# A change to a kernel

A Trainium2 kernel in Tile. Each change is traced through the code before it is run; then its result is given, and at the end why.

## The inputs

From the reference program:

~~~python
D_MODEL = 1024
BATCH = 1
SEQ = 256
DEPTH = 2
HEAD_DIM = 64
ROT_DIM = HEAD_DIM // 4
ROPE_THETA = 500000.0
BLOCK_Q = 128
NORM_EPS = 1e-6
N_EVEN = (DEPTH + 1) // 2
N_ODD = DEPTH // 2
A_HEADS = 8
A_KV_HEADS = 2
IDX_HEADS = 8
IDX_DIM = 32
IDX_ROT = IDX_DIM // 4
TOPK_MAX = 256
B_HEADS = 8
DILATED_PATTERNS = ((128, 1), (512, 4), (2048, 16))
EVEN_SPLITS = (A_HEADS * HEAD_DIM, A_KV_HEADS * HEAD_DIM, A_KV_HEADS * HEAD_DIM,
               IDX_HEADS * IDX_DIM, IDX_DIM, IDX_HEADS,
               B_HEADS * HEAD_DIM, B_HEADS * HEAD_DIM, B_HEADS * HEAD_DIM)
EVEN_IN = sum(EVEN_SPLITS)
EVEN_MIX = (A_HEADS + B_HEADS) * HEAD_DIM
C_HEADS = 8
C_NOPE = 64
C_ROPE = 32
C_V = 64
Q_LORA = 256
KV_LORA = 128
D_RNN = 512
RG_BLOCKS = 8
RG_BW = D_RNN // RG_BLOCKS
CONV_W = 4
RG_C = 8.0
ODD_SPLITS = (Q_LORA, KV_LORA, C_ROPE, D_RNN, D_RNN)
ODD_IN = sum(ODD_SPLITS)
ODD_MIX = C_HEADS * C_V + D_RNN
D_FF = 3584
N_EXPERTS = 8
TOP_K = 2
D_FF_EXPERT = 3584
~~~

The reference program's inputs, by name, type and shape:

~~~text
x: float32 [1, 256, 1024]
ev_norm_mix: float32 [1, 1024]
ev_w_in: float32 [1, 1024, 2600]
ev_w_out: float32 [1, 1024, 1024]
ev_norm_ffn: float32 [1, 1024]
ffn_w_gate: float32 [1, 1024, 3584]
ffn_w_up: float32 [1, 1024, 3584]
ffn_w_down: float32 [1, 3584, 1024]
od_norm_mix: float32 [1, 1024]
od_w_in: float32 [1, 1024, 1440]
mla_q_norm: float32 [1, 256]
mla_w_uq: float32 [1, 256, 768]
mla_kv_norm: float32 [1, 128]
mla_w_ukv: float32 [1, 128, 1024]
rg_conv_w: float32 [1, 4, 512]
rg_conv_b: float32 [1, 512]
rg_w_a: float32 [1, 8, 64, 64]
rg_b_a: float32 [1, 512]
rg_w_x: float32 [1, 8, 64, 64]
rg_b_x: float32 [1, 512]
rg_lambda: float32 [1, 512]
od_w_out: float32 [1, 1024, 1024]
od_norm_ffn: float32 [1, 1024]
moe_router: float32 [1, 1024, 8]
moe_w_gate: float32 [1, 8, 1024, 3584]
moe_w_up: float32 [1, 8, 1024, 3584]
moe_w_down: float32 [1, 8, 3584, 1024]
final_norm: float32 [1024]
~~~

## The kernel

This version passes the check below. Parts that the changes do not touch are left out, as marked.

~~~python
from contextlib import ExitStack
import numpy as np
import concourse.bass as bass
import concourse.tile as tile
from concourse import mybir
F32 = mybir.dt.float32
F32R = mybir.dt.float32r
BF16 = mybir.dt.bfloat16
I32 = mybir.dt.int32
AF = mybir.ActivationFunctionType
ALU = mybir.AluOpType
AXX = mybir.AxisListType.X
PSUM = bass.MemoryType.PSUM
P = 128
S = 256
NT = 2
D = 1024
KD = 8
FF = 3584
NC = 7
NE = 8
CAP = 128
EPS = 1e-6
NEG = -1e30
PICKED = -3e38
TOPK = 64
AHEAD = 3
# ... lines 28 to 34 stand in the diff
CE = {}
_o = 0
for _n, _w in (("ccA", 32), ("ssA", 32), ("ccI", 16), ("ssI", 16), ("cnt", 384), ("cb", 256)):
    CE[_n] = (_o, _o + _w)
    _o += _w
CE_W = _o
CB = {}
_o = 0
for _n, _w in (("idb", 128), ("tri", 128), ("mB", 256), ("low", 128), ("ones", 128)):
# ... lines 44 to 49 stand in the diff
               ("cbias", 4), ("ba", 4), ("bx", 4), ("lam", 4), ("rt", 64)):
    SV[_n] = (_o, _o + _w)
    _o += _w
SV_W = _o
def trunk(tc, I, out):
    nc = tc.nc
    ctx = ExitStack()
# ... lines 57 to 66 stand in the diff
        nc.sync.dma_start(cf, I["cf"])
        sv = glob.tile([P, SV_W], F32, name="sv")
        nc.sync.dma_start(xs[:, :, 512:1024], I["x"][1])
        nc.sync.dma_start(sv, I["sv"])
        cb = glob.tile([P, CB_W], BF16, name="cb")
        def c_f(n):
            return cf[:, CF[n][0]:CF[n][1]]
        def c_b(n):
            return cb[:, CB[n][0]:CB[n][1]]
        def c_s(n):
            return sv[:, SV[n][0]:SV[n][1]]
        idn = c_f("idn")
        sq = glob.tile([P, 512], BF16, name="sq")
        ones = glob.tile([P, P], F32, name="ones")
# ... lines 81 to 83 left out
        def pstile(w=512):
            return ps.tile([P, 512], F32, name="pst", tag="pst")[:, :w]
        def load(src, w, parts=1):
            t = rawp.tile([P, 4096], F32, name="raw", tag="raw")
            n = w // parts
            for i in range(0, w, n):
                nc.sync.dma_start(t[:, i:i + n], src[:, i:i + n])
            return t
        def behind(ins, prev):
            tc.add_manual_dep(ins.ins, prev.ins.name,
                              mybir.DependencyInfo(mybir.DependencyClass.NoSync, mybir.DependencyReason.DATA),
                              reason="order")
            return ins
        def carve(*shapes):
            t = rawp.tile([P, 4096], F32, name="raw", tag="raw")
            o, r = 0, []
            for sh in shapes:
                n = int(np.prod(sh))
                a = t[:, o:o + n]
                o += n
                names = "abcd"[:len(sh)]
                if len(sh) > 1:
                    a = a.rearrange(f"p ({' '.join(names)}) -> p {' '.join(names)}",
# ... lines 107 to 146 stand in the diff
                r = self.ready.pop(0)
                assert r[0].shape[-1] == w
                return r
        ws = Stream()
        for n, w in (("w_idx", 592), ("w_qa", 1024), ("w_kva", 1024), ("w_qb", 1024), ("w_kb", 1024), ("w_vb", 1024)):
            ws.chunk(I[n], [w] * (2 if n == "w_kva" else 4), 4 if n in ("w_idx", "w_qa") else 1)
        for n in range(2):
            ws.chunk(I["w_eo"][n], [1024] * 4)
        for c in range(NC + 1):
            if c < NC:
                ws.chunk(I["f_gu"][2 * c], [1024] * 4)
                ws.chunk(I["f_gu"][2 * c + 1], [1024] * 4)
            if c > 0:
                ws.chunk(I["f_d"][c - 1], [1024] * 4)
        ws.chunk(I["w_c"], [832] * 4)
        ws.chunk(I["w_xr"], [1024] * 4)
        ws.chunk(I["w_uqkv"], [768, 768, 1024])
# ... lines 164 to 175 stand in the diff
            for o, a, b, st, sp in group:
                ins.append(nc.tensor.matmul(o, a[0], b[0], start=st, stop=False))
                ins.append(nc.tensor.matmul(o, a[w], b[1 - w], start=False, stop=False))
            for o, a, b, st, sp in group:
                ins.append(nc.tensor.matmul(o, a[1 - w], b[w], start=False, stop=sp))
            if prev is not None:
                for i in ins:
                    behind(i, prev)
            return ins[-1]
# ... lines 185 to 204 left out
        def trans_split(src, ks, gain, H, L):
            for k0 in range(ks.start, ks.stop, 2):
                n = min(2, ks.stop - k0)
                pt = pstile().rearrange("p (k t) -> p k t", k=2)
                for k in range(n):
                    for tt in range(NT):
                        last = nc.tensor.transpose(pt[:, k, tt * P:(tt + 1) * P], src(k0 + k, tt), idn)
# ... lines 212 to 223 left out
        class Norm:
            def __init__(self, gain, pool=None, fp=None):
                self.gain, self.fp = gain, fp
                self.ss = tiny.tile([P, 2, NT], F32, name="ss", tag="ss")
                if fp is None:
                    self.H = pool.tile([P, KD, S], F32R, name="hTH", tag="hTH")
                    self.L = pool.tile([P, KD, S], F32R, name="hTL", tag="hTL")
            def half(self, n, squares=True):
                ks = range(4 * n, 4 * n + 4)
                def src(k, tt):
                    return xs[:, tt, k * P:(k + 1) * P]
                if self.fp is None:
                    last = trans_split(src, ks, self.gain, self.H, self.L)
                else:
                    for k in range(ks.start, ks.stop, 2):
                        pt = pstile().rearrange("p (k t) -> p k t", k=2)
                        for i in range(2):
                            for tt in range(NT):
                                last = nc.tensor.transpose(pt[:, i, tt * P:(tt + 1) * P], src(k + i, tt), idn)
# ... lines 243 to 249 left out
            def squares(self, n, prev=None):
                for tt in range(NT):
                    i = sumsq(xs[:, tt, n * 512:(n + 1) * 512], sq, self.ss[:, n, tt:tt + 1])
                    if prev is not None:
                        behind(i, prev)
# ... lines 255 to 316 left out
            def __init__(self, b, qT, kT, masks, va, cnt, o, pool, pairs=False):
                self.b, self.ns, self.w = b, b + 1, (b + 1) * P
                self.qT, self.kT, self.masks, self.va, self.cnt = qT, kT, masks, va, cnt
                self.o, self.pool, self.pairs = o, pool, pairs
            def scores(self):
                w = self.w
                sc = pb.tile([P, 2, 512], F32, name="pbt", tag="pbt")
# ... lines 324 to 333 left out
            def turn(self):
                self.pT = self.pool.tile([P, 2, 4, P], F32, name="pT", tag="pT")
                for st in range(self.ns):
                    tp = pstile().rearrange("p (h q) -> p h q", h=4)
                    for h in range(4):
                        nc.tensor.transpose(tp[:, h, :], self.e[:, h, st * P:(st + 1) * P], idn)
                    if self.cnt is None:
                        self.copy = nc.scalar.activation(self.pT[:, st], tp, AF.Copy)
                    else:
                        j = self.b + st
                        m = self.cnt[:, None, j * P:(j + 1) * P].to_broadcast([P, 4, P])
                        nc.vector.tensor_tensor(self.pT[:, st], tp, m, op=ALU.mult)
# ... lines 346 to 351 left out
                rc = tiny.tile([P, 4], F32, name="rc", tag="rc")
# ... lines 353 to 358 left out
        def attend(units, after, before={}):
# ... lines 360 to 371 left out
        def transposes(dst, blocks, rows=P):
# ... lines 373 to 379 left out
        hp = hs_.enter_context(tc.tile_pool(name="hp", bufs=1, reuse_waits="tile"))
        with ExitStack() as ph:
            ev = ph.enter_context(tc.tile_pool(name="ev", bufs=1, reuse_waits="tile"))
            ew = ph.enter_context(tc.tile_pool(name="ew", bufs=2, reuse_waits="tile"))
# ... lines 384 to 422 left out
                acc = ew.tile([P, S], F32, name="acc", tag="acc")
# ... lines 424 to 527 left out
        with ExitStack() as ph:
            ff = ph.enter_context(tc.tile_pool(name="ff", bufs=1, reuse_waits="tile"))
            fw = ph.enter_context(tc.tile_pool(name="fw", bufs=2, reuse_waits="tile"))
            hH, hL, rm = norm.H, norm.L, norm.rstd()
            rb = None
            y = []
            for n in range(2):
                y.append(pb.tile([P, NT, 512], F32, name=f"y{n}", tag="pbt"))
            def ff_down(c, aH, aL):
                for f in range(4):
                    wH, wL = ws.next(1024)
                    group = []
# ... lines 540 to 547 left out
            for c in range(NC):
                aH = fw.tile([P, 4, S], F32R, name="aH", tag="aH")
                aL = fw.tile([P, 4, S], F32R, name="aL", tag="aL")
                for f in range(4):
                    gu = pstile().rearrange("p (a t) -> p a t", a=2)
# ... lines 553 to 568 left out
            _, aH, aL = pend
            turned = None
            for n in range(2):
                m = slice(n * 512, (n + 1) * 512)
                for f in range(0, 4, 2):
                    wH, wL = ws.next(1024)
# ... lines 575 to 577 left out
                    for g in groups if f else [groups[0] + groups[1]]:
                        mm3(g, 1, turned)
                    if n == 1 and f == 0:
                        turned = norm.half(0)
                for tt in range(NT):
                    nc.vector.tensor_tensor(xs[:, tt, m], xs[:, tt, m], y[n][:, tt, :], op=ALU.add)
            norm.half(1)
# ... lines 585 to 590 stand in the diff
            cq, qf, kf = carve((NT, 416), (NT, 8, 96), (NT, 8, 96))
            gr, xr, cn, bdo = carve((4, S), (4, 3 + S), (NT, 384), (1024,))
            bd = bdo.rearrange("p (a j c) -> p a j c", a=2, j=4)
            nc.gpsimd.dma_start(bd, I["bd"])
            nc.gpsimd.memset(xr[:, :, 0:3], 0.0)
            hH, hL, rm = norm.H, norm.L, norm.rstd()
            def proj_ch(dst, hfs):
# ... lines 598 to 670 left out
            def gates():
                for g, dst in ((0, tr), (1, ti)):
                    for j2 in range(2):
                        pt = pstile().rearrange("p (a t) -> p a t", a=2)
                        for a in range(2):
                            j = j2 * 2 + a
                            nc.tensor.matmul(pt[:, a, :], bd[:, g, j, :], xc[:, j, :], start=True, stop=True)
                            nc.scalar.activation(dst[:, j, :], pt[:, a, :], AF.Tanh, scale=0.5,
                                                 bias=hb[:, g * 4 + j:g * 4 + j + 1])
                for j in range(4):
                    nc.scalar.activation(th[:, j, :], tr[:, j, :], AF.Tanh, scale=sp4[:, j:j + 1], bias=sp4[:, j:j + 1])
                for j in range(4):
                    nc.scalar.activation(av[:, j, :], tr[:, j, :], AF.Exp, scale=sm4[:, j:j + 1], bias=sm4[:, j:j + 1])
# ... lines 684 to 715 left out
            hnH = mo.tile([P, NT, D], F32R, name="hnH", tag="hnH")
            hnL = mo.tile([P, NT, D], F32R, name="hnL")
# ... lines 718 to 736 left out
            for a in (1, 0):
                for n in range(2):
                    for k0 in range(4 * a, 4 * a + 4, 2):
                        turned = None
                        if a == 0 and n == 1 and k0 == 2:
                            lps = pb.tile([P, 2, 512], F32, name="lps", tag="pbt")
                            turned = norm.half(0)
                        wH, wL = ws.next(1024)
                        group = []
# ... lines 746 to 751 left out
                        for g in ([group] if k0 != 2 or n == 0 else [group[0::NT], group[1::NT]]):
                            mm3(g, 1, turned)
                    if a == 0:
                        for tt in range(NT):
                            d = xs[:, tt, n * 512:(n + 1) * 512]
                            nc.vector.tensor_tensor(d, d, pts[n][tt], op=ALU.add)
            norm.half(1)
# ... lines 759 to 766 stand in the diff
            gate = mo.tile([P, NT, NE], F32, name="gate")
            den = mo.tile([P, NT], F32, name="den")
            two = mo.tile([P, NT, 8], F32, name="two")
            nc.vector.memset(two, 3.0e38)
            lg = mo.tile([P, NT, NE], F32, name="lg")
            nc.vector.tensor_copy(lg, lps[:, :, 0:NE])
            for tt in range(NT):
                nc.vector.max(top[:, tt, :], lg[:, tt, :])
            nc.vector.tensor_copy(two[:, :, 0:2], top[:, :, 0:2])
            for tt in range(NT):
# ... lines 777 to 796 stand in the diff
                nc.vector.scalar_tensor_tensor(nm, top[:, :, 0], -1.0, rm, op0=ALU.mult, op1=ALU.mult)
                for tt in range(NT):
                    r, b = rm[:, tt:tt + 1], nm[:, tt:tt + 1]
                    nc.scalar.activation(gate[:, tt, :], lg[:, tt, :], AF.Exp, bias=b, scale=r)
                    nc.scalar.activation(den[:, tt:tt + 1], top[:, tt, 1:2], AF.Exp, bias=b, scale=r)
                nc.vector.tensor_scalar(den, den, 1.0, None, op0=ALU.add)
# ... lines 803 to 898 stand in the diff
                for tt in range(NT):
                    sumsq(xs[:, tt, n * 512:(n + 1) * 512], sq, fss[:, tt, n:n + 1])
            def last_rstd():
# ... lines 902 to 965 stand in the diff
            cnt = nc.values_load(mci[0:1, 0:1], min_val=0, max_val=S)
            with tc.If(cnt > CAP):
                with tc.tile_pool(name="dr", bufs=1, space=bass.MemoryType.DRAM) as dr:
                    rd = dr.tile([NE, P, NT, 2], F32, name="rd")
                    for e in range(NE):
                        nc.sync.dma_start(rd[e], route[:, :, :, e])
                    with tc.For_i(0, NE, 1) as e:
# ... lines 973 to 997 stand in the diff
                    nc.vector.scalar_tensor_tensor(of[:, tt, c], xs[:, tt, c], fr[:, tt:tt + 1], gf[:, c],
                                                   op0=ALU.mult, op1=ALU.mult)
                    nc.sync.dma_start(out[0, tt * P:(tt + 1) * P, c], of[:, tt, c])
def _rope_table(rot):
    half = rot // 2
    inv = (1.0 / (np.float32(500000.0) ** (np.arange(half, dtype=np.float32) * np.float32(2.0 / rot)))).astype(np.float32)
    ang = (np.arange(S, dtype=np.float32)[:, None] * inv[None, :]).astype(np.float32)
# ... lines 1005 to 1008 left out
def _consts():
    import ml_dtypes
    cf = np.zeros((P, CF_W), np.float32)
    ce = np.zeros((P, CE_W), np.float32)
    cb = np.zeros((P, CB_W), np.float32)
    def put(n, v):
        if n in CF:
            cf[:, CF[n][0]:CF[n][1]] = v
        else:
            ce[:, CE[n][0]:CE[n][1]] = v
# ... lines 1019 to 1025 stand in the diff
        put("ss" + n, ss)
    d = np.arange(S)[:, None] - np.arange(S)[None, :]
    cnt = ((d >= 0) & (d <= 128)) * 1 + ((d >= 0) & (d <= 512) & (d % 4 == 0)) + ((d >= 0) & (d % 16 == 0))
    put("cnt", np.concatenate([cnt[0:P, 0:P].T, cnt[P:, 0:P].T, cnt[P:, P:].T], 1))
    tri = np.where(d[:P, :P] < 0, NEG, 0.0)
    put("cb", np.concatenate([np.zeros((P, P)), tri], 1))
    putb("idb", np.eye(P))
    putb("tri", tri)
# ... lines 1034 to 1040 stand in the diff
        k, n = w.shape
        return np.ascontiguousarray(w.reshape(k // P, P, n).transpose(1, 0, 2).reshape(P, -1))
    def ch(w):
        n = w.shape[1]
        return np.ascontiguousarray(
            w.reshape(KD, P, n // 512, 4, P).transpose(2, 1, 3, 0, 4).reshape(n // 512, P, 4096))
    def halves(w):
        return w.reshape(P, 4, 2, 512).transpose(0, 2, 1, 3).reshape(P, 4096)
    def col(v):
# ... lines 1050 to 1056 stand in the diff
    A["w_idx"] = kt(np.concatenate([qi, ki, wi], 1))
    A["w_qa"] = kt(qa.reshape(D, 8, 64)[:, perm].reshape(D, 512))
    A["w_kva"] = kt(np.concatenate([ka, va], 1))
    A["w_qb"], A["w_kb"], A["w_vb"] = kt(qb), kt(kb), kt(vb)
    wo = g["ev_w_out"][0]
    wo = np.concatenate([wo[:512].reshape(8, 64, D)[perm].reshape(512, D), wo[512:]], 0)
    A["w_eo"] = np.stack([kt(wo[:, :512]), kt(wo[:, 512:])])
    gu = np.stack([ch(g["ffn_w_gate"][0]), ch(g["ffn_w_up"][0])], 1).reshape(NC, 2, P, 2, 2, 1024)
# ... lines 1065 to 1093 left out
        A[n] = np.ascontiguousarray(
            g[k][0].reshape(NE, KD, P, NC, 512).transpose(0, 3, 2, 1, 4).reshape(NE, NC, P, 4096))
# ... lines 1096 to 1099 left out
def kernel(**inputs):
    import concourse.bacc as bacc
    from concourse.bass_utils import run_bass_kernel_spmd
    A = _layout(inputs)
    nc = bacc.Bacc("TRN2", target_bir_lowering=False, num_devices=1)
    I = {}
    arrays = {}
    for n, a in A.items():
        arrays["in_" + n] = np.ascontiguousarray(a)
        I[n] = nc.dram_tensor("in_" + n, a.shape, mybir.dt.from_np(a.dtype), kind="ExternalInput").ap()
# ... lines 1110 to 1114 left out
~~~

## The check

Each version is built for the chip and then run in the instruction-level simulator with its race detector on. The run must end, and the outputs must be finite and agree with the reference within bounds. A version can fail by a data race, a semaphore race, a deadlock, NaN or inf, wrong values, a read of memory that it has not written, or a refusal by the build. The simulator fills memory that was never written with NaN and refuses most reads of bytes that still belong to an earlier tile. Tile gives a tile its slot at its first write; tiles of one tag take their slots in the order in which the code first writes them, while other ready work may be reordered; a deadlock over slots is found when the kernel is built.

## Change 1, to the kernel above

~~~diff
--- before.py
+++ after.py
@@ -28,7 +28,7 @@
 DEBUG = {}
 CF = {}
 _o = 0
-for _n, _w in (("idn", 128), ("iota", 128), ("ccM", 64), ("ssM", 64)):
+for _n, _w in (("idn", 128), ("ccM", 64), ("ssM", 64)):
     CF[_n] = (_o, _o + _w)
     _o += _w
 CF_W = _o
@@ -44,6 +44,12 @@
     CB[_n] = (_o, _o + _w)
     _o += _w
 CB_W = _o
+CM = {}
+_o = 0
+for _n, _w in (("iota", 128), ("dG", 128), ("dS", 128), ("fold", 128)):
+    CM[_n] = (_o, _o + _w)
+    _o += _w
+CM_W = _o
 SV = {}
 _o = 0
 for _n, _w in (("g_em", 8), ("g_ef", 8), ("g_om", 8), ("g_of", 8), ("g_q", 2), ("g_kv", 1), ("cw", 16),
@@ -57,10 +63,11 @@
     with ctx:
         glob = ctx.enter_context(tc.tile_pool(name="glob", bufs=1))
         tiny = ctx.enter_context(tc.tile_pool(name="tiny", bufs=2))
-        rawp = ctx.enter_context(tc.tile_pool(name="rawp", bufs=6))
-        wp = ctx.enter_context(tc.tile_pool(name="wp", bufs=4))
         pb = ctx.enter_context(tc.tile_pool(name="pb", bufs=2, space=PSUM))
-        ps = ctx.enter_context(tc.tile_pool(name="ps", bufs=4, space=PSUM))
+        pre = ExitStack()
+        rawp = pre.enter_context(tc.tile_pool(name="rawp", bufs=6))
+        wp = pre.enter_context(tc.tile_pool(name="wp", bufs=4))
+        ps = pre.enter_context(tc.tile_pool(name="ps", bufs=4, space=PSUM))
         xs = glob.tile([P, NT, D], F32, name="xs")
         cf = glob.tile([P, CF_W], F32, name="cf")
         nc.sync.dma_start(xs[:, :, 0:512], I["x"][0])
@@ -107,40 +114,26 @@
                                     **{names[i]: sh[i] for i in range(1, len(sh))})
                 r.append(a)
             return r
-        def split(src, w, after=None):
+        def split(src, w):
             h = wp.tile([P, 1024], F32R, name="wH", tag="wH")
             l = wp.tile([P, 1024], F32R, name="wL", tag="wL")
-            i = (nc.scalar.activation(h[:, :w], src, AF.Copy),
-                 nc.vector.tensor_tensor(l[:, :w], src, h[:, :w].bitcast(F32), op=ALU.subtract))
-            if after is not None:
-                for a, b in zip(i, after):
-                    behind(a, b)
+            nc.scalar.activation(h[:, :w], src, AF.Copy)
+            nc.vector.tensor_tensor(l[:, :w], src, h[:, :w].bitcast(F32), op=ALU.subtract)
             return h[:, :w], l[:, :w]
-        class Direct:
-            def chunk(self, src, widths):
-                self.raw, self.at = load(src, sum(widths)), 0
-            def next(self, w):
-                self.at += w
-                return split(self.raw[:, self.at - w:self.at], w)
         class Stream:
             def __init__(self):
                 self.plan, self.ready, self.made = [], [], 0
-                self.spare = None
-            def chunk(self, src, widths, parts=1, spare=False, after=None):
+            def chunk(self, src, widths, parts=1):
                 o = 0
                 for w in widths:
-                    self.plan.append((src if o == 0 else None, sum(widths), o, w, parts, spare, after if o > 0 else None))
+                    self.plan.append((src if o == 0 else None, sum(widths), o, w, parts))
                     o += w
             def fill(self):
                 while len(self.ready) <= AHEAD and self.made < len(self.plan):
-                    src, total, o, n, parts, spare, after = self.plan[self.made]
+                    src, total, o, n, parts = self.plan[self.made]
                     if src is not None:
-                        self.raw = self.spare(src) if spare else load(src, total, parts)
-                    if spare:
-                        piece = self.raw[o // 2048][:, o % 2048:o % 2048 + n]
-                    else:
-                        piece = self.raw[:, o:o + n]
-                    self.ready.append(split(piece, n, after))
+                        self.raw = load(src, total, parts)
+                    self.ready.append(split(self.raw[:, o:o + n], n))
                     self.made += 1
             def next(self, w):
                 self.fill()
@@ -164,12 +157,6 @@
         ws.chunk(I["w_gr"], [1024] * 4)
         for n in range(2):
             ws.chunk(I["w_oo"][n], [1024] * 4)
-        for j in range(NE * NC):
-            q = 2 if j == NE * NC - 1 else 1
-            ws.chunk(I["m_g"][j // NC, j % NC], [1024] * 4)
-            ws.chunk(I["m_u"][j // NC, j % NC], [1024] * 4, q, spare=j == 2)
-            if j > 0:
-                ws.chunk(I["m_d"][(j - 1) // NC, (j - 1) % NC], [1024] * 4, q)
         later = tc.keep_in_program_order
         def mm3(group, w, prev=None):
             ins = []
@@ -585,6 +572,8 @@
             if "ff" in DEBUG:
                 nc.sync.dma_start(DEBUG["ff"].rearrange("t p d -> p t d"), xs)
         mo = ctx.enter_context(tc.tile_pool(name="mo", bufs=1, side="right", reuse_waits="tile"))
+        cm = mo.tile([P, CM_W], F32, name="cm")
+        nc.gpsimd.dma_start(cm, I["cm"])
         with ExitStack() as ph:
             od = ph.enter_context(tc.tile_pool(name="od", bufs=1, reuse_waits="tile"))
             ow = ph.enter_context(tc.tile_pool(name="ow", bufs=2, reuse_waits="tile"))
@@ -759,8 +748,47 @@
             if "od" in DEBUG:
                 nc.sync.dma_start(DEBUG["od"].rearrange("t p d -> p t d"), xs)
         hs_.close()
+        pre.close()
         with ExitStack() as ph:
-            mw = ph.enter_context(tc.tile_pool(name="mw", bufs=2, reuse_waits="tile"))
+            mraw = ph.enter_context(tc.tile_pool(name="mraw", bufs=8, reuse_waits="tile"))
+            wide = ph.enter_context(tc.tile_pool(name="wide", bufs=3, reuse_waits="tile"))
+            mw = ph.enter_context(tc.tile_pool(name="mw", bufs=1, reuse_waits="tile"))
+            pa = ph.enter_context(tc.tile_pool(name="pa", bufs=2, space=PSUM, reuse_waits="tile"))
+            def bank(tag="A", w=512):
+                return pa.tile([P, 512], F32, name=f"b{tag}", tag=tag)[:, :w]
+            class Pieces:
+                def __init__(self, plan):
+                    self.plan, self.ready, self.made = plan, [], 0
+                def fill(self, n=3):
+                    while len(self.ready) < n and self.made < len(self.plan):
+                        src, w, parts = self.plan[self.made]
+                        self.made += 1
+                        raw = mraw.tile([P, 2048], F32, name="mraw", tag="mraw")
+                        q = w // parts
+                        for i in range(0, w, q):
+                            nc.sync.dma_start(raw[:, i:i + q], src[:, i:i + q])
+                        h = wide.tile([P, 2048], F32R, name="wH", tag="wH")
+                        l = wide.tile([P, 2048], F32R, name="wL", tag="wL")
+                        nc.scalar.activation(h[:, :w], raw[:, :w], AF.Copy)
+                        nc.vector.tensor_tensor(l[:, :w], raw[:, :w], h[:, :w].bitcast(F32), op=ALU.subtract)
+                        self.ready.append((h[:, :w], l[:, :w]))
+                def take(self, n):
+                    self.fill(n)
+                    r, self.ready = self.ready[:n], self.ready[n:]
+                    return r
+            def chunk(src):
+                return [(src[:, 0:2048], 2048, 1), (src[:, 2048:4096], 2048, 1)]
+            steps = [(p + i, c) for p in range(0, NE, 2) for c in range(NC) for i in range(2)]
+            plan = []
+            for s in range(len(steps) + 1):
+                if s < len(steps):
+                    plan += chunk(I["m_g"][steps[s]])
+                if s >= 2:
+                    plan += chunk(I["m_d"][steps[s - 2]])
+                if s < len(steps):
+                    plan += chunk(I["m_u"][steps[s]])
+            plan += [(I["m_dl"][:, i:i + 1024], 1024, 1) for i in range(0, 4096, 1024)]
+            ws = Pieces(plan)
             top = mo.tile([P, NT, 8], F32, name="top")
             wk = mo.tile([P, NT, NE], F32, name="wk")
             sel = mo.tile([P, NT, NE], BF16, name="sel")
@@ -777,20 +805,24 @@
                 nc.vector.match_replace(out=wk[:, tt, :], in_to_replace=two[:, tt, :], in_values=lg[:, tt, :],
                                         imm_value=PICKED)
             nc.vector.tensor_tensor(sel, wk, lg, op=ALU.not_equal)
+            pt = bank(w=NE)
+            for tt in range(NT):
+                nc.tensor.matmul(pt, c_b("ones"), sel[:, tt, :], start=tt == 0, stop=tt == 1)
+            few = mo.tile([P, NE], F32, name="few")
+            nc.vector.tensor_scalar(few, pt, float(CAP // 2), None, op0=ALU.is_le)
+            fewi = mo.tile([P, NE], I32, name="fewi")
+            nc.vector.tensor_copy(fewi, few)
+            mc = mo.tile([P, 1], F32, name="mc")
+            nc.vector.tensor_reduce(mc, pt, axis=AXX, op=ALU.max)
+            mci = mo.tile([P, 1], I32, name="mci")
+            nc.vector.tensor_copy(mci, mc)
             posp = mo.tile([P, NT, NE], F32, name="posp")
             for tt in range(NT):
-                pt = pstile(NE)
+                pt = bank("T", NE)
                 nc.tensor.matmul(pt, c_b("low"), sel[:, tt, :], start=True, stop=tt == 0)
                 if tt == 1:
                     nc.tensor.matmul(pt, c_b("ones"), sel[:, 0, :], start=False, stop=True)
                 nc.vector.scalar_tensor_tensor(posp[:, tt, :], pt, 1.0, sel[:, tt, :], op0=ALU.add, op1=ALU.mult)
-            pt = pstile(NE)
-            for tt in range(NT):
-                nc.tensor.matmul(pt, c_b("ones"), sel[:, tt, :], start=tt == 0, stop=tt == 1)
-            mc = mo.tile([P, 1], F32, name="mc")
-            nc.vector.tensor_reduce(mc, pt, axis=AXX, op=ALU.max)
-            mci = mo.tile([P, 1], I32, name="mci")
-            nc.vector.tensor_copy(mci, mc)
             nm = mo.tile([P, NT], F32, name="nm")
             rm = norm.rstd()
             def gates():
@@ -803,96 +835,138 @@
                 nc.vector.reciprocal(den, den)
                 nc.vector.tensor_tensor(gate, gate, sel, op=ALU.mult)
                 nc.vector.tensor_tensor(gate, gate, den[:, :, None].to_broadcast([P, NT, NE]), op=ALU.mult)
-            def onehot(pos, n=2):
-                Se = mw.tile([P, NT, 2, P], F32R, name="Se", tag="Se")
-                for tt in range(NT):
-                    for i in range(n):
-                        nc.vector.tensor_scalar(Se[:, tt, i, :], c_f("iota"), pos[:, tt, i:i + 1], None, op0=ALU.is_equal)
-                return Se[:, :, 0:n, :]
-            def gather(out_, Se, n=2, first=False):
-                xH = mw.tile([P, KD, 2, P], F32R, name="xH", tag="xH")
-                xL = mw.tile([P, KD, 2, P], F32R, name="xL", tag="xL")
-                ST = mw.tile([P, 2, NT, P], F32R, name="ST", tag="ST")
-                rs = tiny.tile([P, 2], F32, name="rs", tag="rc")
-                out_.extend((xH[:, :, i, :], xL[:, :, i, :], ST[:, i], rs[:, i:i + 1]) for i in range(n))
-                for src, dst in ((hnH, xH), (hnL, xL)):
+            def c_m(n):
+                return cm[:, CM[n][0]:CM[n][1]]
+            def onehots(pos, n, e=None):
+                Sg = mw.tile([P, NT, 2, P], F32R, name="Sg", tag="Sg")
+                Ss = mw.tile([P, NT, 2, P], F32R, name="Ss", tag="Ss")
+                io = mw.tile([P, 2, P], F32, name="io", tag="io")
+                for i in range(n):
+                    for a, (d, S_) in enumerate((("dG", Sg), ("dS", Ss))):
+                        at = c_m("iota")
+                        if e is not None:
+                            at = io[:, a, :]
+                            nc.vector.scalar_tensor_tensor(at, c_m(d), few[:, e + i:e + i + 1], c_m("iota"),
+                                                           op0=ALU.mult, op1=ALU.add)
+                        for tt in range(NT):
+                            nc.vector.tensor_scalar(S_[:, tt, i, :], at, pos[:, tt, i:i + 1], None, op0=ALU.is_equal)
+                return Sg[:, :, 0:n, :], Ss[:, :, 0:n, :]
+            def gather(out_, Sg, Ss, n=2, first=False):
+                X = mw.tile([P, KD, 2, 2, P], F32R, name="X", tag="X", bufs=2)
+                ST = mw.tile([P, 2, NT, P], F32R, name="ST", tag="ST", bufs=2)
+                rs = mw.tile([P, 2], F32, name="rs", tag="rs", bufs=2)
+                out_.extend((X[:, :, i], ST[:, i], rs[:, i:i + 1]) for i in range(n))
+                for h, src in enumerate((hnH, hnL)):
                     for k0 in range(0, KD, 2):
-                        pt = pstile().rearrange("p (k i j) -> p k i j", k=2, i=2)[:, :, 0:n, :]
+                        pt = bank("T" if first and k0 % 4 else "A").rearrange("p (k i j) -> p k i j", k=2, i=2)[:, :, 0:n, :]
                         for k in range(2):
                             c = slice((k0 + k) * P, (k0 + k + 1) * P)
                             for tt in range(NT):
-                                nc.tensor.matmul(pt[:, k], src[:, tt, c], Se[:, tt], start=tt == 0, stop=tt == 1)
-                        if first and dst is xL:
-                            nc.vector.tensor_copy(dst[:, k0:k0 + 2, 0:n, :], pt)
+                                nc.tensor.matmul(pt[:, k], src[:, tt, c], Sg[:, tt], start=tt == 0, stop=tt == 1)
+                        yield
+                        if first and h:
+                            nc.vector.tensor_copy(X[:, k0:k0 + 2, 0:n, h, :], pt)
                         else:
-                            nc.scalar.activation(dst[:, k0:k0 + 2, 0:n, :], pt, AF.Copy)
+                            nc.scalar.activation(X[:, k0:k0 + 2, 0:n, h, :], pt, AF.Copy)
                         yield
-                pt = pstile().rearrange("p (i a t) -> p i a t", i=2, a=2)
+                pt = bank().rearrange("p (i a t) -> p i a t", i=2, a=2)
                 for i in range(n):
                     for tt in range(NT):
-                        nc.tensor.transpose(pt[:, i, tt, :], Se[:, tt, i, :].bitcast(F32), idn)
+                        nc.tensor.transpose(pt[:, i, tt, :], Ss[:, tt, i, :].bitcast(F32), idn)
+                yield
                 nc.scalar.activation(ST[:, 0:n], pt[:, 0:n], AF.Copy)
-                pt = pstile(2)
+                yield
+                pt = bank(w=2)
                 for i in range(n):
                     for tt in range(NT):
-                        nc.tensor.matmul(pt[:, i:i + 1], Se[:, tt, i, :].bitcast(F32), rm[:, tt:tt + 1],
+                        nc.tensor.matmul(pt[:, i:i + 1], Ss[:, tt, i, :].bitcast(F32), rm[:, tt:tt + 1],
                                          start=tt == 0, stop=tt == 1)
+                yield
                 nc.vector.tensor_copy(rs[:, 0:n], pt[:, 0:n])
                 yield
-            def ffn_in(ws, xH, xL, rs, between=None):
-                gu = []
-                for i in range(2):
-                    if gu and between is not None:
-                        between()
-                    pt = pstile()
-                    for k0 in range(0, KD, 2):
-                        wH, wL = ws.next(1024)
-                        mm3([(pt, (xH[:, k0 + i, :], xL[:, k0 + i, :]),
-                              (wH[:, i * 512:(i + 1) * 512], wL[:, i * 512:(i + 1) * 512]),
-                              k0 + i == 0, k0 + i == KD - 1) for i in range(2)], 1)
-                    gu.append(pt)
-                h = mw.tile([P, 512], F32, name="h", tag="h")
-                nc.scalar.activation(h, gu[0], AF.Silu, scale=rs)
-                nc.vector.scalar_tensor_tensor(h, gu[1], rs, h, op0=ALU.mult, op1=ALU.mult)
-                return h
-            def flip(h, tags=("aH", "aL")):
-                tp = pstile().rearrange("p (f j) -> p f j", f=4)
-                for f in range(4):
-                    i = nc.tensor.transpose(tp[:, f, :], h[:, f * P:(f + 1) * P], idn)
-                aH = mw.tile([P, 4, P], F32R, name="aH", tag=tags[0], bufs=1 if tags[0] == "aH" else 2)
-                aL = mw.tile([P, 4, P], F32R, name="aL", tag=tags[1], bufs=1 if tags[1] == "aL" else 2)
-                i = (i, nc.scalar.activation(aH, tp, AF.Copy),
-                     nc.vector.tensor_tensor(aL, tp, aH.bitcast(F32), op=ALU.subtract))
-                return aH, aL, i
-            def ffn_out(ws, aH, aL, _, y, first, last, prev=None):
-                for f in range(4):
-                    wH, wL = ws.next(1024)
-                    mm3([(y[n], (aH[:, f, :], aL[:, f, :]),
-                          (wH[:, n * 512:(n + 1) * 512], wL[:, n * 512:(n + 1) * 512]),
-                          first and f == 0, last and f == 3) for n in range(2)], 1, prev if f > 1 else None)
-            def acc(apart=False):
-                if apart:
-                    return [pb.tile([P, 2, 512], F32, name="y", tag="pbt")[:, 0, :] for _ in range(2)]
+            def both(x):
+                return x.rearrange("p h j -> p (h j)")[:, 0:2 * P:2]
+            def products(group, few_):
+                for o, x, b, st, sp in group:
+                    if few_:
+                        nc.tensor.matmul(o, both(x), b[0], start=st, stop=False)
+                    else:
+                        nc.tensor.matmul(o, x[:, 0], b[0], start=st, stop=False)
+                        nc.tensor.matmul(o, x[:, 1], b[0], start=False, stop=False)
+                for o, x, b, st, sp in group:
+                    nc.tensor.matmul(o, both(x) if few_ else x[:, 0], b[1], start=False, stop=sp)
+            def arms(reg, fn):
+                if reg is None:
+                    fn(False)
+                else:
+                    for k in tc.Switch({mybir.EngineType.PE: reg}, 2):
+                        fn(k == 1)
+            def part(w, i):
+                return tuple(x[:, i * 512:(i + 1) * 512] for x in w)
+            def ffn_in(reg, ws, X):
+                pt = bank()
+                ps_ = ws.take(2)
+                def fn(few_):
+                    for j, w in enumerate(ps_):
+                        products([(pt, X[:, 4 * j + k], part(w, k), j + k == 0, j == 1 and k == 3) for k in range(4)], few_)
+                arms(reg, fn)
+                ws.fill()
+                return pt
+            def scaled(pt, rs, tag):
+                r = mw.tile([P, 512], F32, name=tag, tag=tag)
+                nc.scalar.activation(r, pt, AF.Copy, scale=rs)
+                return r
+            def turn(reg, gu):
+                tps = [bank("T").rearrange("p (f j) -> p f j", f=4) for _ in gu]
+                def fn(few_):
+                    for tp, x in zip(tps, gu):
+                        for f in range(4):
+                            c = slice(f * P, (f + 1) * P)
+                            if few_:
+                                nc.tensor.matmul(tp[:, f, :], x[:, c], c_m("fold"), start=True, stop=True)
+                            else:
+                                nc.tensor.transpose(tp[:, f, :], x[:, c], idn)
+                arms(reg, fn)
+                return tps
+            def activate(tps):
+                s = mw.tile([P, 4, P], F32, name="s", tag="s")
+                nc.scalar.activation(s, tps[0], AF.Silu)
+                nc.vector.tensor_tensor(s, s, tps[1], op=ALU.mult)
+                a = mw.tile([P, 4, 2, P], F32R, name="a", tag="a", bufs=2)
+                nc.scalar.activation(a[:, :, 0, :], s, AF.Copy)
+                nc.vector.tensor_tensor(a[:, :, 1, :], s, a[:, :, 0, :].bitcast(F32), op=ALU.subtract)
+                return a
+            def ffn_out(reg, ws, a, y, first, last):
+                ps_ = ws.take(2)
+                def fn(few_):
+                    for j, w in enumerate(ps_):
+                        products([(y[n], a[:, 2 * j + f], part(w, 2 * f + n), first and j + f == 0,
+                                   last and j + f == 2) for f in range(2) for n in range(2)], few_)
+                arms(reg, fn)
+            def acc():
                 y = pb.tile([P, 2, 512], F32, name="y", tag="pbt")
                 return [y[:, 0, :], y[:, 1, :]]
             def y_split(y, ns=(0, 1), yy=None):
                 if yy is None:
-                    yy = rawp.tile([P, 4, 1024], F32R, name="yy", tag="raw")
+                    yy = mraw.tile([P, 2, 1024], F32R, name="yy", tag="mraw")
                 yH, yL = (yy[:, i, :].rearrange("p (n c) -> p n c", n=2) for i in range(2))
                 for n in ns:
                     nc.scalar.activation(yH[:, n, :], y[n], AF.Copy)
                     nc.vector.tensor_tensor(yL[:, n, :], y[n], yH[:, n, :].bitcast(F32), op=ALU.subtract)
                 return yH, yL
-            def combine(yH, yL, gcol, ST, ns=(0, 1), prev=None):
+            def combine(yH, yL, gcol, ST, ns=(0, 1), tags="A"):
                 for n in ns:
                     for tt in range(NT):
-                        pt = pstile()
-                        i = nc.tensor.matmul(pt, ST[:, tt, :], yH[:, n, :], start=True, stop=False)
-                        if prev is not None:
-                            behind(i, prev)
+                        pt = bank(tags[(2 * n + tt) % len(tags)])
+                        nc.tensor.matmul(pt, ST[:, tt, :], yH[:, n, :], start=True, stop=False)
                         nc.tensor.matmul(pt, ST[:, tt, :], yL[:, n, :], start=False, stop=True)
+                        yield
                         d = xs[:, tt, n * 512:(n + 1) * 512]
                         nc.vector.scalar_tensor_tensor(d, pt, gcol[:, tt, :], d, op0=ALU.mult, op1=ALU.add)
+                        yield
+            def run(steps_):
+                for _ in steps_:
+                    pass
             fss = mo.tile([P, NT, 2], F32, name="fss")
             fr = mo.tile([P, NT], F32, name="fr")
             def squares(n):
@@ -902,64 +976,80 @@
                 t = tiny.tile([P, NT], F32, name="sst", tag="sst")
                 nc.vector.tensor_tensor(t, fss[:, :, 0], fss[:, :, 1], op=ALU.add)
                 nc.vector.tensor_copy(fr, rsqrt_mean(t, NT, D))
-            def spare(src):
-                r = [mw.tile([P, 2048], F32, name=f"w{t}", tag=t) for t in ("xH", "xL")]
-                for i in range(2):
-                    nc.sync.dma_start(r[i], src[:, i * 2048:(i + 1) * 2048])
-                return r
-            ws.spare = spare
-            cur = []
-            Se = onehot(posp[:, :, 0:2])
-            steps_ = gather(cur, Se, first=True)
-            for _ in range(KD):
-                next(steps_)
-            steps = [(e, c) for e in range(NE) for c in range(NC)]
-            done = prev = turned = None
-            for e, c in steps:
-                act = {}
-                def between():
-                    if done is not None:
-                        combine(*done)
-                    if prev is not None:
-                        act["a"] = flip(prev[0])
-                    next(steps_, None)
-                    next(steps_, None)
-                    if e == 0 and c == 1:
-                        gates()
-                if c == 0:
-                    xH, xL, ST, rs = cur.pop(0)
-                h = ffn_in(ws, xH, xL, rs, between)
-                if (e, c) == steps[-1]:
-                    gf = mw.tile([P, D], F32, name="gf", tag="xL")
-                    nc.gpsimd.dma_start(gf, I["g_f"].to_broadcast([P, D]))
-                    aH, aL, (turned, *after) = flip(h, ("xH", "xL"))
-                    ws.chunk(I["m_dl"], [1024] * 4, 4, after=after)
-                done = None
-                if prev is not None:
-                    _, pe_, pc, py, pST = prev
-                    ffn_out(ws, *act["a"], py, pc == 0, pc == NC - 1, turned)
-                    if pc == NC - 1:
-                        done = (*y_split(py), gate[:, :, pe_:pe_ + 1], pST)
-                if c == 0:
-                    y = acc(e == NE - 1)
-                if e + 1 < NE and e % 2 == 1 and c == 0:
-                    steps_ = gather(cur, onehot(posp[:, :, e + 1:e + 3]))
-                prev = (h, e, c, y, ST)
-            yy = None
-            for n in range(2):
-                for f in range(0, 4, 2):
-                    wH, wL = ws.next(1024)
-                    i = mm3([(y[n], (aH[:, f + i, :], aL[:, f + i, :]),
-                          (wH[:, i * 512:(i + 1) * 512], wL[:, i * 512:(i + 1) * 512]), False, f + i == 3)
-                         for i in range(2)], 1)
-                if n == 0:
-                    yy = rawp.tile([P, 4, 1024], F32R, name="yy", tag="raw")
-                    part = y_split(y, (0,), yy)
-            y_split(y, (1,), yy)
-            for n in range(2):
-                combine(*part, gate[:, :, NE - 1:NE], ST, (n,), i)
-                squares(n)
-            last_rstd()
+            regs = [nc.tensor.value_load(fewi[0:1, e:e + 1], min_val=0, max_val=1) for e in range(NE)]
+            gf = mw.tile([P, D], F32, name="gf", tag="gf")
+            nc.gpsimd.dma_start(gf, I["g_f"].to_broadcast([P, D]))
+            with tc.manual_schedule(engines={mybir.EngineType.PE, mybir.EngineType.DVE, mybir.EngineType.Activation}):
+                cur = []
+                ws.fill(1)
+                run(gather(cur, *onehots(posp[:, :, 0:2], 2, 0), first=True))
+                ws.fill()
+                jobs = []
+                def job():
+                    if not jobs:
+                        return None
+                    try:
+                        next(jobs[0])
+                        return jobs[0]
+                    except StopIteration:
+                        jobs.pop(0)
+                        return job()
+                y, kept, held = {}, {}, {}
+                n_steps = len(steps)
+                for s in range(n_steps + 1):
+                    if s < n_steps:
+                        e, c = steps[s]
+                        if c == 0:
+                            assert e < 2 or e % 2 or not jobs
+                            kept[e] = cur.pop(0)
+                        X, ST, rs = kept[e]
+                        pt = ffn_in(regs[e], ws, X)
+                        if s == 0:
+                            gates()
+                        g = scaled(pt, rs, "g")
+                    if s >= 1:
+                        tps = turn(regs[steps[s - 1][0]], held.pop(s - 1))
+                    j1 = job()
+                    if j1 is not None:
+                        next(j1)
+                    j2 = None
+                    if s >= 2:
+                        e2, c2 = steps[s - 2]
+                        if c2 == 0:
+                            y[e2] = acc()
+                        ffn_out(regs[e2], ws, held.pop(("a", s - 2)), y[e2], c2 == 0, c2 == NC - 1)
+                        j2 = job()
+                        ws.fill()
+                    if s >= 1:
+                        held["a", s - 1] = activate(tps)
+                    if j2 is not None:
+                        next(j2)
+                    if s >= 2 and c2 == NC - 1:
+                        jobs.append(combine(*y_split(y[e2]), gate[:, :, e2:e2 + 1], kept[e2][1]))
+                    if s < n_steps:
+                        pt = ffn_in(regs[e], ws, X)
+                        held[s] = (g, scaled(pt, rs, "u"))
+                        if e % 2 == 1 and c == 0 and e + 1 < NE:
+                            jobs.append(gather(cur, *onehots(posp[:, :, e + 1:e + 3], 2, e + 1)))
+                for j in jobs:
+                    run(j)
+                a, yy = held.pop(("a", n_steps - 1)), None
+                e = NE - 1
+                for n in range(2):
+                    ps_ = ws.take(2)
+                    def fn(few_):
+                        for j, w in enumerate(ps_):
+                            products([(y[e][n], a[:, 2 * j + f], part(w, f), False, j + f == 2) for f in range(2)], few_)
+                    arms(regs[e], fn)
+                    ws.fill()
+                    if n == 0:
+                        yy = mraw.tile([P, 2, 1024], F32R, name="yy", tag="mraw")
+                        part_ = y_split(y[e], (0,), yy)
+                y_split(y[e], (1,), yy)
+                for n in range(2):
+                    run(combine(*part_, gate[:, :, e:e + 1], kept[e][1], (n,), "AT"))
+                    squares(n)
+                last_rstd()
             route = mo.tile([P, NT, 2, NE], F32, name="route")
             nc.vector.tensor_scalar(route[:, :, 0, :], posp, -float(CAP), None, op0=ALU.add)
             nc.vector.tensor_copy(route[:, :, 1, :], gate)
@@ -973,25 +1063,20 @@
                         re = tiny.tile([P, NT, 2], F32, name="re", tag="mx")
                         nc.sync.dma_start(re, rd[bass.ds(e, 1)].rearrange("a p t g -> (a p) t g"))
                         def w(n, c):
-                            return I[n][bass.ds(e, 1), c].rearrange("a p n -> (a p) n")
+                            return chunk(I[n][bass.ds(e, 1), c].rearrange("a p n -> (a p) n"))
                         got = []
-                        for _ in gather(got, onehot(re[:, :, 0:1], 1), 1):
-                            pass
-                        (xH, xL, ST, rs), = got
+                        run(gather(got, *onehots(re[:, :, 0:1], 1), 1))
+                        (X, ST, rs), = got
                         y = acc()
                         for c in range(NC):
-                            dw = Direct()
-                            def take():
-                                dw.chunk(w("m_u", c), [1024] * 4)
-                            dw.chunk(w("m_g", c), [1024] * 4)
-                            h = ffn_in(dw, xH, xL, rs, take)
-                            dw.chunk(w("m_d", c), [1024] * 4)
-                            ffn_out(dw, *flip(h), y, c == 0, c == NC - 1)
-                        combine(*y_split(y), re[:, :, 1:2], ST)
+                            dw = Pieces(w("m_g", c) + w("m_u", c) + w("m_d", c))
+                            gu = [scaled(ffn_in(None, dw, X), rs, t) for t in ("g", "u")]
+                            ffn_out(None, dw, activate(turn(None, gu)), y, c == 0, c == NC - 1)
+                        run(combine(*y_split(y), re[:, :, 1:2], ST))
                     for n in range(2):
                         squares(n)
                     last_rstd()
-            of, = carve((NT, D))
+            of = mraw.tile([P, NT, D], F32, name="of", tag="mraw")
             for tt in range(NT):
                 for n in range(2):
                     c = slice(n * 512, (n + 1) * 512)
@@ -1019,7 +1104,11 @@
     def putb(n, v):
         cb[:, CB[n][0]:CB[n][1]] = v
     put("idn", np.eye(P))
-    put("iota", np.arange(1, P + 1)[None, :])
+    cm = np.zeros((P, CM_W), np.float32)
+    j = np.arange(P)
+    for n, v in (("iota", j + 1), ("dG", j // 2 - j), ("dS", j % 64 - j)):
+        cm[:, CM[n][0]:CM[n][1]] = v[None, :]
+    cm[:, CM["fold"][0]:CM["fold"][1]] = (j % 64)[:, None] == (j // 2)[None, :]
     for n, rot in (("A", 16), ("I", 8), ("M", 32)):
         cc, ss = _rope_table(rot)
         put("cc" + n, cc)
@@ -1034,7 +1123,7 @@
     putb("mB", np.where(cnt[P:] > 0, 0.0, NEG))
     putb("low", (np.arange(P)[:, None] < np.arange(P)[None, :]))
     putb("ones", 1.0)
-    return cf, ce, cb.astype(ml_dtypes.bfloat16)
+    return cf, ce, cm, cb.astype(ml_dtypes.bfloat16)
 def _layout(inp):
     g = {k: np.asarray(v) for k, v in inp.items()}
     def kt(w):
@@ -1050,7 +1139,7 @@
         return v.reshape(-1, P).T
     A = {}
     A["x"] = g["x"].reshape(NT, P, 2, 512).transpose(2, 1, 0, 3)
-    A["cf"], A["ce"], A["cb"] = _consts()
+    A["cf"], A["ce"], A["cm"], A["cb"] = _consts()
     w = g["ev_w_in"][0]
     qa, ka, va, qi, ki, wi, qb, kb, vb = np.split(w, np.cumsum([512, 128, 128, 256, 32, 8, 512, 512]), axis=1)
     perm = [0, 4, 1, 5, 2, 6, 3, 7]
~~~

### Trace

1. Hunks in order.
- `CF` loses `iota` (512 B); new table `CM`: `iota`, `dG`, `dS`, `fold`, 512 columns.
- `rawp`, `wp`, `ps` move to stack `pre`; `pb` stays in `ctx`.
- `split`, `Stream` lose `after`/`spare`; `Direct` goes; the expert plan leaves `ws`.
- `cm` in `mo`, loaded by gpsimd DMA.
- `pre.close()`, then pools `mraw` (8), `wide` (3), `mw` (1), `pa` (2, tags A and T), class `Pieces`, `steps`, `plan`.
- `few`/`fewi` counts; `posp` through tag T.
- `onehots`, `gather`, `products`, `arms`, `turn`, `activate`, `ffn_out`, `combine` rewritten.
- Main loop under `manual_schedule`, `regs` on PE.
- Overflow loop, `of`, `_consts`, `_layout` follow.

2. Space in the expert phase. Old: `rawp` 98304, `wp` 32768, `mw` 2×(2048+8192+8192+2048+2048)+4096 = 49152; sum 180224. New: `mraw` 65536, `wide` 49152, `mw` Sg 2048, Ss 2048, io 1024, X 32768, ST 4096, g/u/s 6144, a 8192, gf 4096 = 60416; sum 175104. Adding cm 2048, minus 512 for `iota`, plus a few small tiles, stays below 180224, which fitted. PSUM: `pb` 2×2 banks, `pa` 2 tags × 2 banks; 8 in all. In the odd phase growth is about 1.6 KiB and its total cannot be formed from the printed lines.

3. Do the pool lifetimes hold? `hs_.close()` precedes `pre.close()`, and `ph` opens afterwards. `lps` sits in `pb`, which lives on. The expert code uses `bank`, never `pstile` or `carve`; the odd phase's `pstile` calls come earlier. Closed for the printed lines.

4. New constants: does something write them before they are read? `_consts` returns `cf, ce, cm, cb`, `_layout` unpacks the same four, and `kernel` declares every array of `A`. `nc.gpsimd.dma_start(cm, I["cm"])` fills all 512 columns. `c_f("iota")` was only seen in the removed `onehot`.

5. Arithmetic of the small-count arm. For count ≤ 64, `few`=1, so Sg compares with `j//2+1`: columns 2m and 2m+1 both hold token m. `both` merges [P,2,128] and takes 0:256:2, giving 64 H columns then 64 L columns. Output row j is thus token j%64. Ss compares with `j%64+1`, so `rs` and `ST` match those rows. `turn` multiplies by `fold[j,q] = (j%64 == q//2)`, adding the H row and the L row and duplicating each token, so `a` again has the token at even columns. `ST` sums both halves of y. With `few`=0 both tables are `iota` and the old form results. Position 0 matches nothing, since every `at` is ≥ 1. The values agree; the extra L·L term only helps.

6. Accumulation flags. `ffn_in`: start only at j+k=0 on the first matmul, stop at j=1,k=3 on the last. `ffn_out`: y[0] and y[1] are separate banks, each started at c2=0, j+f=0. In `gather` and `rs`, groups within a bank run one after another; the Trainium skill's PSUM page says `first_mm` clears bits, not data, so a finished neighbour keeps its values.

7. Plan against takes. s=0: g0, u0. s=2: g2, d0, u2. s=56: d54, then four `m_dl` pieces. The loop takes two for g, two for d when s ≥ 2, two for u; the tail takes 2+2. Parts: piece j of m_d holds f=2j,2j+1, offset `2f+n`; piece j of m_g holds k=4j..4j+3. All match.

8. `wide` has 3 slots. After `take(2)` one piece is ready; `ws.fill()` writes two more only after the matmuls of the two taken were issued. No wait on a later reader.

9. Tag `g`, bufs=1: at step s, `scaled(pt, rs, "g")` is written before `turn` of s-1 reads the old g. Is this a cycle? ACT's g(s) waits for PE's turn(s-1). On PE, in front of that turn stands only ffn_in(s), whose weights were split earlier. The turn needs g(s-1), u(s-1), both earlier on ACT, and T banks read by activate(s-2), also earlier. So PE advances without g(s), provided order is held per engine, as the `engines=` set indicates. u(s) is written after that turn. No cycle.

10. Other single or double tags. `a`: a(s-1) is written after ffn_out(s-2) consumed its tile. Bank A runs pt_g, j1, j2, pt_u, and each tile is read before the tile two later is written; T is read by `activate` in the same step. y: lps, then y[0], y[1]; y[0] is split at s=14 and y[2] starts at s=16; y[1] at 15, y[3] at 17.

11. Jobs. gather(2,3) is appended at s=1: 10 units, two per step, done by s=6; needed at s=14. At s=14 and 15 the combines (4 units each) arrive, then gather(4,5): finished by s=23, needed at 28. The assert holds at 14 and 28, the combine being appended after it. At s=42 the same spacing repeats. Sg/Ss rewritten at s=15 and 29 are long consumed; ST's reuse comes behind the combines.

12. `mraw` mixes raw loads and `yy`. yy0 is at s=14, yy1 is tile 7 after it, and tile 8 is loaded at s=15's u fill while combine0 ends at s=16. Would tile 8 need yy0's slot? Under strict rotation its ACT split would stand before u(15), turn(15) would wait, and combine0's remaining units would stand behind that turn: a cycle. But slots are taken from a free pool, and the other six hold raws whose splits were issued earlier. Under that rule it closes.

13. `Switch` arms hold PE matmuls only; weights are taken outside, so both arms read the same tiles. The first write of a bank lies in an arm, so its slot wait must cover both arms; those lines are the builder's. `fewi` is written on all partitions as int32 before `value_load`.

14. Overflow path: `Pieces` gives g, u, d in the order taken; X, ST, rs are fully written for n=1; `of` is 8192 B in an `mraw` slot. `gf` has its own tile. gpsimd touches no PSUM.

15. Weighing: no printed line yields wrong values or an unwritten read. The riskiest new access is the `yy`/raw sharing of `mraw`, closed by free-pool allocation; next is g's single buffer, closed by PE's turn not needing g(s). The residual risk is a slot deadlock. The forecast is a pass.

Verdict before the run: it passes the check (chance of passing: 69 in 100).

### Result

The version passed the check. It also gave the right result on a Trainium2 chip.

## Why change 1 passed

A near version read memory that it had not written, or went out of bounds:

~~~text
RuntimeError: Attempt to read data for sbuf tensor rs_8797 (id: 1045) accessed memory that's potentially conflicting with
  - rs_4979 (line 857, 
~~~

From that version to this one:

~~~diff
--- before.py
+++ after.py
@@ -855,5 +855,5 @@
                 X = mw.tile([P, KD, 2, 2, P], F32R, name="X", tag="X", bufs=2)
                 ST = mw.tile([P, 2, NT, P], F32R, name="ST", tag="ST", bufs=2)
-                rs = tiny.tile([P, 2], F32, name="rs", tag="rc")
+                rs = mw.tile([P, 2], F32, name="rs", tag="rs", bufs=2)
                 out_.extend((X[:, :, i], ST[:, i], rs[:, i:i + 1]) for i in range(n))
                 for h, src in enumerate((hnH, hnL)):
@@ -1001,4 +1001,5 @@
                         e, c = steps[s]
                         if c == 0:
+                            assert e < 2 or e % 2 or not jobs
                             kept[e] = cur.pop(0)
                         X, ST, rs = kept[e]
@@ -1018,6 +1019,5 @@
                             y[e2] = acc()
                         ffn_out(regs[e2], ws, held.pop(("a", s - 2)), y[e2], c2 == 0, c2 == NC - 1)
-                        if len(jobs) > 1:
-                            j2 = job()
+                        j2 = job()
                         ws.fill()
                     if s >= 1:
~~~

The riskiest place is the deadline of the `gather` jobs: the X, ST and `rs` of experts 4 and 5 must be finished before `kept[e] = cur.pop(0)` at s=28. `cur` is filled at the generator's first `next`, so the pop succeeds even when the gather is unfinished. The unconditional `j2 = job()` gives two units a step: the combines take units from s=15 to 18, the ten gather units run from s=19 to 23, and the assert checks that `jobs` is empty.

The near version ran `j2` only `if len(jobs) > 1`. There s=15 does one unit, s=16 to 18 two each, and s=19 the last combine unit and gather unit 1. After that only one job is left, so units 2 to 9 run at s=20 to 27. Unit 10, which writes `rs`, comes at s=28, after `scaled(pt, rs, "g")` has read it.

The message fits: with two slots, the third `rs` (`rs_8797`) likely takes the first one's (`rs_4979`), and both names are tiles of `rs`, line 857. Moving `rs` to `mw` keeps two buffers, so by the code that alone would not write it sooner; that combination was not run. The deciding rule, a value's write must stand before its read in program order, comes from the code and the message.

The trace in hindsight. The forecast was right. Step 11 decided it: it counted two units a step, gather(2,3) done by s=6, gather(4,5) by s=23 and needed at 28, and the recount agrees. Step 15 ranks `mraw` sharing as the riskiest access, though the job deadline was the closer risk. Steps 9, 12 and 13 rested on builder behaviour: order held per engine, slots from a free pool, and the slot wait for a bank first written inside a `Switch` arm. The build and simulator pass settles that no slot deadlock arises, and the chip gave the right result. It does not say which slot `mraw` tile 8 takes. Step 3 rested partly on left-out lines.

To carry over. When a software pipeline advances generator jobs a fixed number of units per step, count the units, queueing behind earlier jobs included, from the step that appends a job to the step that first reads its last output. A handle that is already available does not show that its tile is written.
